# A change to a kernel

A Trainium2 kernel in raw Bass. Each change is traced through the code before it is run; then its result is given, and at the end why.

## The inputs

From the reference program:

~~~python
D_MODEL = 1024
BATCH = 1
SEQ = 1024
DEPTH = 1
RET_HEADS = 4
RET_DK = 64
RET_DV = 128
RET_QK = RET_HEADS * RET_DK
RET_V = RET_HEADS * RET_DV
CHUNK = 128
FOX_HEADS = 8
FOX_DH = 64
FOX_W = FOX_HEADS * FOX_DH
Q_BLOCK = 128
D_FF = -(-8 * D_MODEL // (3 * 256)) * 256
ROPE_BASE = 10000.0
EPS = 1e-6
IN_SIZES = (RET_QK, RET_QK, RET_V, RET_V, FOX_W, FOX_W, FOX_W, FOX_HEADS, D_MODEL, D_MODEL)
IN_COLS = sum(IN_SIZES)
ROPE_THETA = 10000.0
RMS_EPS = 1e-6
NEG_INF = -1e30
MLA_HEADS = 8
MLA_Q_RANK = 256
MLA_KV_RANK = 128
MLA_NOPE_DIM = 64
MLA_ROPE_DIM = 32
MLA_V_DIM = 64
MLA_QK_DIM = MLA_NOPE_DIM + MLA_ROPE_DIM
MLA_WIDTH = MLA_HEADS * MLA_V_DIM
DIL_CONFIGS = ((128, 1), (512, 4), (2048, 16))
DIL_GROUPS = len(DIL_CONFIGS)
DIL_HEADS_PER_GROUP = 8
DIL_HEAD_DIM = 64
DIL_HEADS = DIL_GROUPS * DIL_HEADS_PER_GROUP
DIL_QKV_WIDTH = DIL_HEADS * DIL_HEAD_DIM
DIL_WIDTH = DIL_HEADS_PER_GROUP * DIL_HEAD_DIM
IN_WIDTH = sum(IN_SPLITS)
def setup_inputs(seed=0):
    out = dict(first_inputs(seed))
    for name, value in second_inputs(seed + 1).items():
        if name != "x":
            out[name + "_2"] = value
    return out
def setup_inputs(seed=0):
    import zlib
    import numpy as np
    out = dict(_drawn_inputs(seed))
    spreads = {}
    factors = {'g_mix': 3.223,
     'g_ret_norm': 8.0,
     'g_fox_q': 8.0,
     'g_fox_k': 8.0,
     'g_ffn': 4.223,
     'attn_norm_g_2': 8.0,
     'b_gate_2': 22.437,
     'mla_q_norm_g_2': 8.0,
     'mla_kv_norm_g_2': 8.0,
     'final_norm_g_2': 2.669}
    for name, (base, spread) in spreads.items():
        noise = np.random.default_rng([zlib.crc32(name.encode()), seed]).standard_normal(out[name].shape)
        drawn = base * np.exp(spread * noise) if base else spread * noise
        out[name] = __import__('jax').numpy.asarray(drawn.astype(out[name].dtype))
    for name, factor in factors.items():
        out[name] = (out[name] * factor).astype(out[name].dtype)
    return out
~~~

## The kernel

This version passes the check below. Parts that the changes do not touch are left out, as marked.

~~~python
from contextlib import ExitStack
import numpy as np
import concourse.bass as bass
from concourse import mybir
F32 = mybir.dt.float32
F32R = mybir.dt.float32r
I32 = mybir.dt.int32
ACT = mybir.ActivationFunctionType
ALU = mybir.AluOpType
AX = mybir.AxisListType.X
P = 128
S = 1024
D = 1024
NT = S // P
# ... lines 15 to 130 left out
        elif what in ("v0", "v1"):
# ... lines 132 to 180 left out
    def did(self, ins, step):
        assert self.steps[self.n % self.per] == step, (step, self.steps[self.n % self.per])
        self.n += 1
        ins.then_inc(self.sem, 1)
    def wait(self, eng, step, i=0):
        eng.wait_ge(self.sem, self.at(step, i))
    def wait_before(self, eng, step, i=0):
        eng.wait_ge(self.sem, self.at(step, i) - self.per)
def flat(*parts):
    out = []
    for x in parts:
        out += [x] if isinstance(x, str) else list(x)
    return out
def build_two_blocks(nc, x, g_mix, b_forget, g_ret, g_fq, g_fk, g_ffn, pos, g_attn, b_gate,
                     g_mq, g_mkv, g_final, consts, stream, out, stop=None, dbg=None):
    root = ExitStack()
    with root:
# ... lines 198 to 209 left out
        ps = root.enter_context(nc.psum_tensor("ps", [P, 8, HALF], F32))
# ... lines 211 to 304 left out
        def feature_step(pe, u, k, bank, line, step, halves=(0, 1)):
# ... lines 306 to 316 left out
        def feature_block(pe, u, bank, line, step, after=None):
# ... lines 318 to 511 left out
        class Retention:
            LEAD = 2
            def __init__(self, scope):
                self.Z = sb("ret_z", [P, NT, HALF], F32, scope)
                self.Vh = sb("ret_vh", [P, NT, HALF], F32R, scope)
                self.Vl = sb("ret_vl", [P, NT, HALF], F32R, scope)
# ... lines 518 to 542 left out
                self.a = Line(sem("ret_act"), flat(
                    [f"z{t}" for t in ts], [f"vh{t}" for t in ts], "qkh0", "k2h0",
                    *[flat(f"sh{c}", [f"sg{c // 2}.0", f"sg{c // 2}.1"] if c % 2 else [], [f"qkh{c + 1}", f"k2h{c + 1}"] if c < last else [],
                           square(c - 1) if c else [], f"sth{c}" if c < last else [], f"o{c}") for c in ts], square(last)))
                self.v = Line(sem("ret_dve"), flat(
                    "a", "b", "c", "d", "o1", "o2", [f"vl{t}" for t in ts], "st0", "gam0", "gam1", "qkl0", "k2l0",
# ... lines 549 to 552 left out
                self.p = Line(sem("ret_pe"), flat(
                    [f"gz{t}" for t in ts], [f"gv{t}" for t in ts], "qk0",
# ... lines 555 to 564 left out
            def act(self, act):
# ... lines 566 to 573 left out
                for t in range(NT):
                    p.wait(act, f"gv{t}")
                    a.did(copy(self.Vh[:, t, :], ps[:, t, :]), f"vh{t}")
# ... lines 577 to 614 left out
            def dve(self, dve):
# ... lines 616 to 628 left out
                for t in range(NT):
                    a.wait(dve, f"vh{t}")
                    v.did(tt(self.Vl[:, t, :], ps[:, t, :], self.Vh[:, t, :], ALU.subtract), f"vl{t}")
# ... lines 632 to 700 left out
            def pe(self, pe, u0):
# ... lines 702 to 704 left out
                gemm_tokens(pe, k8, HALF, u0 + 8, lambda t: a.wait(pe, f"z{t}"), p, [f"gv{t}" for t in range(NT)])
# ... lines 706 to 708 left out
                vv = dict(h=self.Vh, l=self.Vl)
# ... lines 710 to 725 left out
                v.wait(pe, f"vl{NT - 1}")
# ... lines 727 to 784 left out
        class Streamed:
            HEADS, PROJ, MAX, OUT, LEAD, RING = 8, 2, 4, 6, 1, 2
            MAXIMA_FIRST = False
            def __init__(self, name, branch, units, start, scale, first, prep):
# ... lines 789 to 799 left out
                for s in self.slots:
# ... lines 801 to 811 left out
                    for line, names in zip((steps_a, steps_v, steps_p), prep(s)):
# ... lines 813 to 846 left out
            def alloc(self, scope):
                n = self.name
                self.Vh = sb(n + "_vh", [P, NT, self.HEADS, 65], F32R, scope)
                self.Vl = sb(n + "_vl", [P, NT, self.HEADS, 64], F32R, scope)
# ... lines 851 to 927 left out
            def pe(self, pe, u0):
# ... lines 929 to 936 left out
                        a.wait(pe, f"row{n}")
                        self.scores_first(pe, n)
                    pairs = self.score_pairs(n // 2, slice(P * kt.kt, P * kt.kt + P), slice(u.q0 + kt.at, u.q0 + HALF))
                    for q, (m, r) in enumerate(pairs):
                        ins = nc.tensor.matmul(self.scores(g), m, r, start=q == 0, stop=q == len(pairs) - 1)
                    if kt.mask is not None:
                        ins = nc.tensor.matmul(ps[:, g % self.RING, kt.at:kt.at + P], identr[:], kt.mask, start=False, stop=True, skip_group_check=True)
                    p.did(ins, f"st{g}")
                def second(s):
                    n, j = self.tiles[s]
                    u, kt, h = self.units[n], self.units[n].tiles[j], n // 2
                    if j == 0:
                        if n >= 2:
                            v.wait(pe, f"on{n - 2}")
                        else:
                            self.out_first(pe, n)
                    v.wait(pe, f"lo{s}")
                    final = j == len(u.tiles) - 1
                    hi, lo = self.PTh[:, s % self.RING, kt.at:HALF], self.PTl[:, s % self.RING, kt.at:HALF]
                    o = self.OUT + n % 2
                    nc.tensor.matmul(ps[0:65, o, kt.at:HALF], self.Vh[:, kt.kt, h, :], hi, start=j == 0, stop=False)
                    nc.tensor.matmul(ps[0:64, o, kt.at:HALF], self.Vl[:, kt.kt, h, :], hi, start=False, stop=False)
                    p.did(nc.tensor.matmul(ps[0:65, o, kt.at:HALF], self.Vh[:, kt.kt, h, :], lo, start=False, stop=final), f"pv{s}")
                for s in self.slots:
                    g = s + self.LEAD
                    late = 0 <= g < G and self.waits_for_row(g)
                    if 0 <= g < G and not late:
                        scores(g)
                    if 0 <= s < G:
                        second(s)
                    if late:
                        scores(g)
                    self.pe_prep(pe, s, u0)
                    for m, (n, t) in enumerate(self.maxima_at(s)):
                        u = self.units[n]
                        keys, mask = u.maxima[t]
                        if m == 0:
                            self.max_free(pe, f"mx{n}.{t}")
                        if n % 2 == 0 and t == 0:
                            self.max_operands(pe, n // 2)
                        for col in range(0, keys, HALF):
                            w, (bank, at) = min(HALF, keys - col), self.max_place(n, t)
                            bank += self.MAX + col // HALF
                            q, k = self.max_pair(n // 2, slice(u.q0 + P * t, u.q0 + P * t + P), slice(col, col + w))
                            ins = nc.tensor.matmul(ps[:, bank, at:at + w], q, k, start=True, stop=True)
                            if mask is not None and col + w == keys:
                                ins = nc.tensor.matmul(ps[:, bank, at + w - P:at + w], identr[:], mask, start=False, stop=True, skip_group_check=True)
                        p.did(ins, f"mx{n}.{t}")
                    for n in self.rows_at(s):
                        self.max_free(pe, f"r{n}")
                        for t in range(4):
                            ins = nc.tensor.matmul(ps[0:1, self.MAX, P * t:P * t + P], self.nm[:, n, t:t + 1], identr[:], start=True, stop=True)
                        p.did(ins, f"r{n}")
                    for n in self.ended(s - 2):
                        a.wait(pe, f"ev{n}")
                        for c in range(4):
                            ins = nc.tensor.transpose(ps[:, self.OUT + n % 2, c:c + 1], self.OS[64:65, n % 2, P * c:P * c + P], ident[64:65, 64:65])
                        p.did(ins, f"lt{n}")
                    for n in self.ended(s - 3):
                        v.wait(pe, f"rc{n}")
                        for c in range(4):
                            ins = nc.tensor.transpose(ps[0:64, self.OUT + n % 2, P * c:P * c + P], self.rinv[:, n % 2, c:c + 1].to_broadcast([P, 64]), ident[:])
                        p.did(ins, f"bc{n}")
        class Fox(Streamed):
            MX_AT, ROW_AT, NEWTON = ((-7, -6, -5, -4), (-1, -1, -1, 0)), (-2, 4), 3
            V_BANKS = (0, 1, 6, 7)
            STEPS = (2, 0, 1, 2, 2, 2, 2, 1, 1, 1, 2)
            def __init__(self, scope):
                ts = range(NT)
                self.causal_t = sb("fox_causal_t", [P, P], F32R, scope)
                units = [self.unit(qb) for qb in (1, 0)]
                self.V_ORDER = (2, 3, 0, 1, 4, 5, 6, 7)
                def prep(s):
                    at = lambda step, d: [f"{step}.{h}" for h in self.at(d, s)]
                    one = lambda slot, *steps: list(steps) if s == slot else []
                    return (flat(at("x", -13), at("sq", -12), one(-10, "ch"), one(-9, "w0", "w1"), at("e", -9), one(-8, "w2", "w3"),
                                 at("c", -8), one(-8, "ct0", "ct1"), at("qh", -7), at("kh", -6)),
                            flat(one(-12, *[f"carry{t}" for t in range(1, NT)], "cum", "nc"), at("sel", -12),
                                 *[at(x, -11) for x in flat("s", "half", "y0", *[[f"sq{j}", f"hf{j}", f"y{j + 1}"] for j in range(self.NEWTON)], "r")],
                                 at("mul", -10), one(-9, "cc0", "cc1"), one(-9, "wl0", "wl1"), one(-8, "wl2", "wl3"), at("ql", -3), at("kl", -2)),
# ... lines 1017 to 1024 stand in the diff
                self.X, self.SQ = sb("fox_x", [P, S], F32, scope), sb("fox_sq", [P, S], F32, scope)
                self.lf = sb("fox_lf", [P, 4, 64], F32, scope)
                self.carry = sb("fox_carry", [P, 64], F32, scope)
                self.bf = sb("fox_bf", [P, 8], F32, scope)
                self.ch = sb("fox_ch", [P, 64], F32R, scope)
                self.cc = sb("fox_cc", [P, NT, 8, 2], F32, scope)
                self.gcol = sb("fox_gcol", [P, 1], F32, scope)
                self.blk = sb("fox_blk", [P, 2], F32, scope)
                self.sel = sb("fox_sel", [P, 8], F32, scope)
                self.nw = sb("fox_nw", [P, 4, 16], F32, scope)
                self.loaded, self.causal_set, self.fixed = sem("fox_loaded"), sem("fox_causal_set"), sem("fox_fixed")
            def unit(self, qb):
                tiles = [KeyTile(k, max(0, P * (k - 4 * qb)), self.causal_t[:] if k >= 4 * qb else None) for k in range(4 * qb + 4)]
                return Unit(0, HALF * qb, HALF, tiles, [(P * (4 * qb + t + 1), causal_r[:]) for t in range(4)])
            def row(self, h, cols):
                return self.E[96:97, h % 2, cols]
            def score_pairs(self, h, keys, cols):
                b = h % 2
                return ((self.F[:, b, keys], self.G[:, b, cols]), (self.C[0:97, b, keys], self.E[0:97, b, cols]))
            def max_pair(self, h, q, k):
                return self.E[0:80, h % 2, q], self.C[0:80, h % 2, k]
            def projected(self):
                return ps[:, self.PROJ:self.PROJ + 2, :].rearrange("p a b -> p (a b)")
            def v_pair(self, T, b):
                return T[:, 2 * b:2 * b + 2, 4:8, 0:64]
            def v_bank(self, b):
                return ps[:, self.V_BANKS[b], :].rearrange("p (t h d) -> p t h d", t=2, h=4)
            def max_guests(self, s):
                one = lambda slot, *use: [use] if s == slot else []
                return (one(-13, "v", "tot", "cum") + [("v", f"sum.{h}", f"s.{h}") for h in self.at(-11, s)]
                        + [("v", f"spread.{h}", f"mul.{h}") for h in self.at(-10, s)] + one(-8, "a", "ct", "ct1"))
            def max_place(self, n, t):
                return ((0, 0), (0, P), (1, 0), (0, 0))[t] if n % 2 else (0, 0)
            def spread_out(self):
                return ps[:, self.MAX:self.MAX + 2, :].rearrange("p a b -> p (a b)")
            def act_first(self, act):
                a, v, p = self.a, self.v, self.p
                act.dma_start(self.bf[:], b_forget[0].partition_broadcast(P)).then_inc(self.loaded, 16)
                for half, g in ((0, g_fq), (1, g_fk)):
                    act.dma_start(self.gcol[64 * half:64 * half + 64, :], g.rearrange("a p -> p a"), allow_slow_non_contiguous=True).then_inc(self.loaded, 16)
                act.dma_start(self.sel[:], const("sel")).then_inc(self.loaded, 16)
                act.dma_start(self.SQ[:, 0:P], const("causal_t")).then_inc(self.loaded, 16)
# ... lines 1067 to 1075 stand in the diff
                a.wait(act, "e")
                a.did(nc.scalar.activation(self.lf[:, 2, :], self.lf[:, 2, :], ACT.Ln, bias=1.0), "ln")
                act.wait_ge(self.causal_set, 1)
            def act_prep(self, act, s):
                a, v, p = self.a, self.v, self.p
                copy = lambda out, x: nc.scalar.activation(out, x, ACT.Copy)
                for h in self.at(-13, s):
                    p.wait(act, f"g.{h}")
                    if h:
                        v.wait(act, f"kl.{h - 1}")
                    a.did(copy(self.X[:], self.projected()), f"x.{h}")
                for h in self.at(-12, s):
                    a.wait(act, f"x.{h}")
                    if h:
                        p.wait(act, f"spread.{h - 1}")
                    a.did(nc.scalar.activation(self.SQ[:], self.X[:], ACT.Square), f"sq.{h}")
                if s == -10:
                    v.wait(act, "nc")
                    a.did(copy(self.ch[:], self.lf[:, 0, :]), "ch")
                if s == -9:
                    p.wait(act, "gw")
                    for b in (0, 1):
                        a.did(copy(self.v_pair(self.Vh, b), self.v_bank(b)), f"w{b}")
                for h in self.at(-9, s):
                    v.wait(act, f"mul.{h}")
                    if h >= 2:
                        p.wait(act, f"st{self.per * h - 13}")
                    a.did(copy(self.E[0:64, h % 2, :], self.X[0:64, :]), f"e.{h}")
                if s == -8:
                    for b in (2, 3):
                        a.did(copy(self.v_pair(self.Vh, b), self.v_bank(b)), f"w{b}")
                for h in self.at(-8, s):
                    a.did(copy(self.C[0:64, h % 2, :], self.X[64:128, :]), f"c.{h}")
                if s == -8:
                    p.wait(act, "ct")
                    for b in range(2):
                        a.did(copy(self.C[64:80, b, :], ps[0:16, self.MAX:self.MAX + 2, :].rearrange("p a b -> p (a b)")), f"ct{b}")
                for h in self.at(-7, s):
                    a.did(copy(self.G[0:64, h % 2, :], self.X[0:64, :]), f"qh.{h}")
                for h in self.at(-6, s):
                    a.did(copy(self.F[64:128, h % 2, :], self.X[64:128, :]), f"kh.{h}")
# ... lines 1117 to 1122 stand in the diff
                    nc.vector.memset(to, x).then_inc(self.fixed, 1)
                dve.wait_ge(self.fixed, 7)
                nc.vector.memset(self.C[96:97, :, :].bitcast(F32), 1.0).then_inc(self.fixed, 1)
# ... lines 1126 to 1131 stand in the diff
                v.wait(dve, "y")
                v.did(ts(lf[:, 0, :], lf[:, 1, :], -1.0, None, ALU.mult), "ny")
# ... lines 1134 to 1142 stand in the diff
                v.did(nc.vector.memset(self.carry[:, 0:8], 0.0), "carry0")
            def dve_prep(self, dve, s):
                a, v, p = self.a, self.v, self.p
                tt, ts = nc.vector.tensor_tensor, nc.vector.tensor_scalar
                if s == -12:
                    p.wait(dve, "tot")
                    for t in range(1, NT):
                        v.wait(dve, f"carry{t - 1}")
                        v.did(tt(self.carry[:, 8 * t:8 * t + 8], self.carry[:, 8 * t - 8:8 * t], ps[:, self.MAX, 56 + 8 * t:64 + 8 * t], ALU.add), f"carry{t}")
                    v.wait(dve, f"carry{NT - 1}")
                    v.did(tt(self.lf[:, 2, :], self.carry[:], ps[:, self.MAX, 0:64], ALU.add), "cum")
                    v.wait(dve, "cum")
                    v.did(ts(self.lf[:, 0, :], self.lf[:, 2, :], -1.0, None, ALU.mult), "nc")
                var, seed, y, t = (self.nw[:, j, :] for j in range(4))
                stt = nc.vector.scalar_tensor_tensor
                def newton(j, h):
                    v.wait(dve, f"y{j}.{h}")
                    v.did(tt(t, y, y, ALU.mult), f"sq{j}.{h}")
                    v.wait(dve, f"sq{j}.{h}")
                    v.did(stt(t, t, -0.5, var, ALU.mult, ALU.mult), f"hf{j}.{h}")
                    v.wait(dve, f"hf{j}.{h}")
                    v.did(stt(y, t, 1.5, y, ALU.add, ALU.mult), f"y{j + 1}.{h}")
                for h in self.at(-12, s):
                    if h >= 2:
                        p.wait(dve, f"st{self.per * h - 13}")
                    v.did(nc.vector.tensor_copy(self.E[64:80, h % 2, :], self.sel[64:80, h:h + 1].to_broadcast([16, S])), f"sel.{h}")
                for h in self.at(-11, s):
                    p.wait(dve, f"sum.{h}")
                    v.did(ts(var, ps[:, self.MAX, 0:16], EPS, None, ALU.add), f"s.{h}")
                    v.wait(dve, f"s.{h}")
                    v.did(ts(seed.bitcast(I32), var.bitcast(I32), 1, None, ALU.logical_shift_right), f"half.{h}")
                    v.wait(dve, f"half.{h}")
                    v.did(ts(y.bitcast(I32), seed.bitcast(I32), -1, 1597463007, ALU.mult, ALU.add), f"y0.{h}")
                    for j in range(self.NEWTON):
                        newton(j, h)
                    v.wait(dve, f"y{self.NEWTON}.{h}")
                    v.did(nc.vector.tensor_copy(self.SQ[:].rearrange("p (a b) -> p a b", b=64), y.unsqueeze(2).to_broadcast([P, 16, 64])), f"r.{h}")
                for h in self.at(-10, s):
                    p.wait(dve, f"spread.{h}")
                    v.did(nc.vector.scalar_tensor_tensor(self.X[:], self.X[:], self.gcol[:, 0:1], self.spread_out(), ALU.mult, ALU.mult), f"mul.{h}")
                if s == -9:
                    a.wait(dve, "ch")
                    x = lambda T: T.rearrange("p (t h) -> p t h", h=8)
                    v.did(nc.vector.tensor_copy(self.cc[:, :, :, 0], x(self.ch[:].bitcast(F32))), "cc0")
                    v.did(tt(self.cc[:, :, :, 1], x(self.lf[:, 0, :]), x(self.ch[:].bitcast(F32)), ALU.subtract), "cc1")
                for slot, banks in ((-9, (0, 1)), (-8, (2, 3))):
                    for b in banks if s == slot else ():
                        a.wait(dve, f"w{b}")
                        v.did(tt(self.v_pair(self.Vl, b), self.v_bank(b), self.v_pair(self.Vh, b), ALU.subtract), f"wl{b}")
                for h in self.at(-3, s):
                    a.wait(dve, f"qh.{h}")
                    v.did(tt(self.G[64:128, h % 2, :], self.X[0:64, :], self.G[0:64, h % 2, :], ALU.subtract), f"ql.{h}")
                for h in self.at(-2, s):
                    a.wait(dve, f"kh.{h}")
                    v.did(tt(self.F[0:64, h % 2, :], self.X[64:128, :], self.F[64:128, h % 2, :], ALU.subtract), f"kl.{h}")
            def pe_first(self, pe, u0):
                gemm_tokens(pe, [[(k, 0)] for k in range(KT)], 264, u0, lambda t: ret.v.wait(pe, f"ot{t // 4}.{t % 4}"), self.p, [f"gv{t}" for t in range(NT)])
                pe.wait_ge(self.causal_set, 1)
                pe.wait_ge(self.fixed, 8)
            def project(self, pe, s, u0):
                a, v, p = self.a, self.v, self.p
                for h in range(self.HEADS):
                    o = s - (-9 if h == 1 else self.per * h - 24)
                    steps = (2,) * 8 if h == 1 else self.STEPS
                    if 0 <= o < len(steps):
                        for n in range(sum(steps[:o]), sum(steps[:o + 1])):
                            if n == 0:
                                if h:
# ... lines 1211 to 1216 stand in the diff
                self.project(pe, s, u0)
                if s == -13:
                    self.max_free(pe, "tot")
                    p.did(nc.tensor.matmul(ps[:, self.MAX, 0:64], upper, self.lf[:, 1, :], start=True, stop=True), "cum")
                    p.did(nc.tensor.matmul(ps[:, self.MAX, 64:128], ones, self.lf[:, 1, :], start=True, stop=True), "tot")
                for h in self.at(-11, s):
                    self.max_free(pe, f"sum.{h}")
                    a.wait(pe, f"sq.{h}")
                    for t in range(NT):
                        ins = nc.tensor.matmul(ps[:, self.MAX, 2 * t:2 * t + 2], self.SQ[:, P * t:P * t + P], self.blk[:], start=True, stop=True)
                    p.did(ins, f"sum.{h}")
                for h in self.at(-10, s):
                    self.max_free(pe, f"spread.{h}")
                    v.wait(pe, f"r.{h}")
                    for t in range(NT):
                        ins = nc.tensor.transpose(ps[:, self.MAX + t // 4, P * (t % 4):P * (t % 4) + P], self.SQ[:, P * t:P * t + P], ident[:])
                    p.did(ins, f"spread.{h}")
                if -13 <= s <= -10:
                    j = s + 13
                    use_unit(pe, u0 + 10 + j)
                    for k in (2 * j, 2 * j + 1):
                        c = 256 * (k % 2)
                        for t in range(NT):
                            for q, (x, w) in enumerate(((hth, wh), (hth, wl), (htl, wh))):
                                ins = nc.tensor.matmul(ps[:, self.V_BANKS[t // 2], 256 * (t % 2):256 * (t % 2) + 256], x[:, k, P * t:P * t + P], w[:, j % 2, c:c + 256],
                                                       start=k == 0 and q == 0 and t % 2 == 0, stop=k == KT - 1 and q == 2, skip_group_check=True)
                                if k % 2 == 0 and t == 0 and q == 0:
                                    ins.then_inc(begun, 1)
                    if j == 3:
                        p.did(ins, "gw")
                if s == -8:
                    self.max_free(pe, "ct")
                    v.wait(pe, "cc1")
                    for t in range(NT):
                        ins = nc.tensor.transpose(ps[0:16, self.MAX + t // 4, P * (t % 4):P * (t % 4) + P], self.cc[:, t].rearrange("p h c -> p (h c)"), ident[:])
                    p.did(ins, "ct")
            def max_first(self, pe):
                self.v.wait(pe, "ls")
            def max_operands(self, pe, h):
                self.a.wait(pe, f"c.{h}")
                self.v.wait(pe, f"sel.{h}")
            def scores_first(self, pe, n):
                if n == 0:
                    self.v.wait(pe, "wl3")
                if n % 2 == 0:
                    self.v.wait(pe, f"kl.{n // 2}")
            def out_first(self, pe, n):
                self.v.wait(pe, "wl3")
        class Merge:
            ORDER = ("g1a", "s2x2", "s1x1", "s3x3", "g2c", "s4d", "u2x4")
            BANK = dict(g1a=0, s2x2=1, s1x1=2, s3x3=1, g2c=0, s4d=2, u2x4=1)
            RAW = dict(g1a=0, g2c=1, u2x4=3)
            SUM = dict(s1x1=0, s2x2=1, s3x3=2, s4d=3)
            PAIRS = KT - LEAD
            def __init__(self, name, scope, branches, bias, blocks, begins):
                self.name, self.bias, self.br, self.blocks, self.begins = name, bias, branches, blocks, begins
                with ExitStack() as over:
                    self.W = sb(name + "_raw", [P, 2, 4, HALF], F32, over)
                    self.Wh = sb(name + "_wh", [P, 7, HALF], F32R, over)
                    sb(name + "_pad0", [P, HALF], F32, over)
                    self.sums = sb(name + "_sums", [P, 4, HALF], F32, over)
                    self.fx, self.Xh, self.Xl = {}, {}, {}
                    def low_of(x):
                        with ExitStack() as full:
                            self.fx[x] = sb(f"{name}_{x}", [P, 4, HALF], F32, full)[:]
                        self.Xl[x] = sb(f"{name}_{x}l", [P, 4, HALF], F32R, over)
                    low_of("x3")
                    self.Wl = sb(name + "_wl", [P, 7, HALF], F32R, over)
                    sb(name + "_pad1", [P, HALF], F32, over)
                    for x in ("x2", "x1"):
                        self.Xh[x] = sb(f"{name}_{x}h", [P, 4, HALF], F32R, over)
                        low_of(x)
                    sb(name + "_gates", [P, 4 * S], F32, over)
                    self.c1 = sb(name + "_c1", [P, HALF], F32, over)
                    self.u = sb(name + "_u", [P, HALF], F32, over)
                    sb(name + "_pad2", [P, 16], F32, over)
                    self.Xh["x3"] = sb(f"{name}_x3h", [P, 4, HALF], F32R, over)
                self.OTh = sb(name + "_oth", [P, 8, S], F32R, scope)
                self.OTl = sb(name + "_otl", [P, 8, S], F32R, scope)
                self.M = sb(name + "_m", [P, KT, S], F32, scope)
# ... lines 1297 to 1461 left out
                def tt(out, x, y, step, op=ALU.subtract):
                    v.did(nc.vector.tensor_tensor(out, x, y, op), step)
# ... lines 1464 to 1828 left out
                def tt(out, x, y, step, op=ALU.subtract):
                    v.did(nc.vector.tensor_tensor(out, x, y, op), step)
# ... lines 1831 to 2820 left out
        class Latents(Streamed):
# ... lines 2822 to 2824 left out
            def __init__(self, scope, lat, ahead):
                self.lat, self.ahead = lat, ahead
                units = [Unit(0, HALF * qb, HALF, [KeyTile(k, 0) for k in range(NT)], [(S, None)] * 4) for qb in range(2)]
                def prep(s):
# ... lines 2829 to 2838 left out
                super().__init__("mla", 2, units, -7, MLA_SCALE, first, prep)
# ... lines 2840 to 2883 left out
            def values_high(self, act, j):
                self.p.wait(act, f"v{j}")
                for b in range(4):
                    self.a.did(nc.scalar.activation(self.v_pair(self.Vh, j, b), self.v_made(j, b), ACT.Copy), f"w{j}.{b}")
# ... lines 2888 to 2928 left out
            def dve_first(self, dve):
# ... lines 2930 to 2934 left out
                nc.vector.memset(self.Vh[:, :, :, 64].bitcast(F32), 1.0).then_inc(self.fixed, 1)
# ... lines 2936 to 2946 left out
            def values_low(self, dve, j):
                for b in range(4):
                    self.a.wait(dve, f"w{j}.{b}")
                    self.v.did(nc.vector.tensor_tensor(self.v_pair(self.Vl, j, b), self.v_made(j, b), self.v_pair(self.Vh, j, b), ALU.subtract), f"wl{j}.{b}")
# ... lines 2951 to 3092 left out
        class Dilated:
            HEADS, SLOTS, RING, LEAD = 8, 10, (2, 3, 0), 2
            PAIRS0 = ((0, 7), (1, 2), (3, 4), (5, 6))
            def __init__(self, scope):
# ... lines 3097 to 3102 left out
                self.Vh = sb("dil_vh", [P, 24, 2, 65], F32R, scope)
                self.Vl = sb("dil_vl", [P, 24, 2, 64], F32R, scope)
# ... lines 3105 to 3125 left out
                def prep_a(s):
                    return flat(thirds(s, 0, "vh"), split(s, 0, first + rest), f"x{s}.1", split(s, 1, first), f"x{s}.2", split(s, 1, rest), thirds(s, 1, "vh"),
                                split(s, 2, first + rest), f"sz{s}", f"row{s}", f"rw{s}", f"table{s}")
                def prep_v(s):
                    one = lambda g: [f"t2{s}.{g}", f"add{s}.{g}"]
                    norm = lambda w: [f"{w}{s - 1}"] if s else []
                    return flat(thirds(s, 0, "vl"), one(0), norm("rc"), f"ql{s}.0", f"kl{s}.0", norm("on"), f"t1{s}.1", one(1),
                                f"t1{s}.2", [f"mx{s}.{m}" for m in maxima[:4]], f"nr{s}", one(2), f"nc{s}", f"ql{s}.1", f"kl{s}.1", thirds(s, 1, "vl"),
                                [f"mx{s}.{m}" for m in maxima[4:]], f"mn{s}", f"ql{s}.2", [f"gt{s}"] if s < 7 else [])
                def between(s, n):
                    return flat({2: f"r2{s}", 3: f"kl{s}.2", 6: thirds(s, 2, "vl"), 7: [f"t1{s + 1}.0"] if s < 7 else []}.get(n, []))
                def gated(s):
                    return [f"mx{s}.{m}" for m in maxima[:4]] + [f"cl{s}", f"z{s}"]
                self.a = Line(sem("dil_act"), flat(
                    [f"zv1.{t}" for t in range(NT)], [f"tab{b}" for b in range(4)],
                    [f"zv2.{t}" for t in range(NT)], "x0.0", prep_a(0),
                    *[flat([f"x{s + 1}.0"] if s < 7 else [], *[[f"hi{s}.{n}", f"p{s}.{n}"] + (thirds(s, 2, "vh") if n == 5 else []) for n in N], f"ev{s}",
# ... lines 3143 to 3223 left out
            def act(self, act):
# ... lines 3225 to 3239 left out
                for g in (1, 2):
                    for t in range(NT):
                        p.wait(act, f"gv{g}.{t}")
# ... lines 3243 to 3272 left out
                def v_load(s, q):
                    if s % 2 == 0:
                        if q:
                            v.wait(act, f"vl{s // 2}.{q - 1}")
# ... lines 3277 to 3279 left out
                def v_high(s, q):
                    if s % 2 == 0:
# ... lines 3282 to 3284 left out
                        a.did(nc.scalar.activation(self.Vh[:, 8 * q:8 * q + 8, :, 0:64],
                                                   self.sz[:].rearrange("p (k h d) -> p k h d", k=8, h=2), ACT.Copy), f"vh{s // 2}.{q}")
                def prepare(s):
# ... lines 3288 to 3293 left out
                    elif self.gates_there(s):
                        v.wait(act, f"vl{s // 2}.2")
# ... lines 3296 to 3306 left out
                    if s % 2 == 0 or s == 7:
                        v.wait(act, f"vl{s // 2}.{2 if s == 7 else 1}")
# ... lines 3309 to 3353 left out
            def dve(self, dve):
# ... lines 3355 to 3360 left out
                nc.vector.memset(self.Vh[:, :, :, 64].bitcast(F32), 1.0).then_inc(self.fixed, 1)
# ... lines 3362 to 3399 left out
                def v_low(s, q):
                    if s % 2 == 0:
                        a.wait(dve, f"vh{s // 2}.{q}")
                        v.did(tt(self.Vl[:, 8 * q:8 * q + 8, :, :], self.sz[:].rearrange("p (k h d) -> p k h d", k=8, h=2),
                                 self.Vh[:, 8 * q:8 * q + 8, :, 0:64], ALU.subtract), f"vl{s // 2}.{q}")
# ... lines 3405 to 3413 left out
                def prepare(s):
# ... lines 3415 to 3444 left out
                    v.did(tt(self.nm[:, 0:8], self.nm[:, 0:8], self.nc[:], ALU.min), f"mn{s}")
# ... lines 3446 to 3490 left out
            def pe(self, pe, u0, fill):
                a, v, p = self.a, self.v, self.p
                k8 = [[(k, 0)] for k in range(KT)]
                gv = lambda j: [f"gv{j}.{t}" for t in range(NT)]
                gemm_tokens(pe, k8, HALF, u0, lambda t: None, p, gv(1), made=1)
# ... lines 3496 to 3502 left out
                gemm_tokens(pe, k8, HALF, u0 + 8, lambda t: a.wait(pe, f"tab{t}" if t < 4 else f"zv1.{t}"), p, gv(2))
# ... lines 3504 to 3539 left out
                def maxima(s, k):
# ... lines 3541 to 3554 left out
                    v.wait(pe, f"mn{s}")
# ... lines 3556 to 3587 left out
                def second(s, n):
                    sl, hh = self.slots[n], s % 2
                    v.wait(pe, f"lo{s}.{n}")
                    for tile, at in sl.tiles:
                        k = self.v_tile(sl.g, tile)
                        vh, vl = self.Vh[:, k, hh, :], self.Vl[:, k, hh, :]
                        parts = self.pieces(sl.g, tile, at)
                        hi, lo = self.PTh[:, n % 3, :], self.PTl[:, n % 3, :]
                        for out, cols, first in parts:
                            nc.tensor.matmul(out(65), vh, cols(hi), start=first, stop=True, skip_group_check=True)
                        for out, cols, first in parts:
                            nc.tensor.matmul(out(64), vl, cols(hi), start=False, stop=True, skip_group_check=True)
                        for out, cols, first in parts:
                            ins = nc.tensor.matmul(out(65), vh, cols(lo), start=False, stop=True, skip_group_check=True)
# ... lines 3602 to 3615 left out
                for s in range(self.HEADS):
# ... lines 3617 to 3629 left out
                    if s % 2 == 0:
                        v.wait(pe, f"vl{s // 2}.1")
                    for n in range(self.SLOTS):
                        if n == 8 and s % 2 == 0:
                            v.wait(pe, f"vl{s // 2}.2")
# ... lines 3635 to 3836 left out
~~~

## The check

Each version is built for the chip and then run in the instruction-level simulator with its race detector on. The run must end, and the outputs must be finite and agree with the reference within bounds. A version can fail by a data race, a semaphore race, a deadlock, NaN or inf, wrong values, a read of memory that it has not written, or a refusal by the build. The simulator fills memory that was never written with NaN and refuses most reads of bytes that still belong to an earlier tile.

## Change 1, to the kernel above

~~~diff
--- before.py
+++ after.py
@@ -1017,8 +1017,8 @@
                             flat([f"g.{h}" for h in range(self.HEADS) if s == (-2 if h == 1 else self.per * h - 14)],
                                  one(-13, "cum", "tot"), at("sum", -11), at("spread", -10), one(-10, "gw"), one(-8, "ct")))
                 super().__init__("fox", 1, units, -24, 1.0,
-                                 (flat("f", [f"vh{t}" for t in self.V_ORDER], "e", "ln"),
-                                  flat("gq", "y", "ny", "ab", "mn", [f"vl{t}" for t in self.V_ORDER], "ls", "carry0"), [f"gv{t}" for t in ts]), prep)
+                                 (flat([f"vh{t}" for t in self.V_ORDER[0:2]], "f", [f"vh{t}" for t in self.V_ORDER[2:]], "e", "ln"),
+                                  flat("gq", [f"vl{t}" for t in self.V_ORDER[0:2]], "y", "ny", "ab", "mn", [f"vl{t}" for t in self.V_ORDER[2:]], "ls", "carry0"), [f"gv{t}" for t in ts]), prep)
                 self.alloc(scope)
                 f = lambda name: sb("fox_" + name, [P, 2, S], F32R, scope)
                 self.E, self.C, self.F, self.G = f("e"), f("c"), f("f"), f("g")
@@ -1067,9 +1067,12 @@
                 act.wait_ge(self.loaded, 80)
                 nc.scalar.activation(self.causal_t[:], self.SQ[:, 0:P], ACT.Copy).then_inc(self.causal_set, 1)
                 act.wait_ge(self.fixed, 8)
-                p.wait(act, f"gv{NT - 1}")
-                a.did(nc.scalar.activation(self.lf[:, 0, :].rearrange("p (t h) -> p t h", h=8), ps[:, :, 256:264], ACT.Copy), "f")
                 for t in self.V_ORDER:
+                    if t == self.V_ORDER[0]:
+                        p.wait(act, f"gv{max(self.V_ORDER[0:2])}")
+                    elif t == self.V_ORDER[2]:
+                        p.wait(act, f"gv{NT - 1}")
+                        a.did(nc.scalar.activation(self.lf[:, 0, :].rearrange("p (t h) -> p t h", h=8), ps[:, :, 256:264], ACT.Copy), "f")
                     a.did(nc.scalar.activation(self.Vh[:, t, 0:4, 0:64], ps[:, t, 0:256].rearrange("p (h d) -> p h d", h=4), ACT.Copy), f"vh{t}")
                 v.wait(act, "ab")
                 a.did(nc.scalar.activation(self.lf[:, 2, :], self.lf[:, 2, :], ACT.Exp, scale=-1.0), "e")
@@ -1117,6 +1120,10 @@
             def dve_first(self, dve):
                 a, v, p = self.a, self.v, self.p
                 tt, ts = nc.vector.tensor_tensor, nc.vector.tensor_scalar
+                def first_low(tiles):
+                    for t in tiles:
+                        a.wait(dve, f"vh{t}")
+                        v.did(tt(self.Vl[:, t, 0:4, :], ps[:, t, 0:256].rearrange("p (h d) -> p h d", h=4), self.Vh[:, t, 0:4, 0:64], ALU.subtract), f"vl{t}")
                 for n, (to, x) in enumerate(((self.E[64:97, :, :].bitcast(F32), 0.0), (self.C[64:97, :, :].bitcast(F32), 0.0),
                                              (self.Vh[:, :, :, 64].bitcast(F32), 1.0), (self.blk[0:64, 0:1], 1.0 / 64), (self.blk[64:128, 0:1], 0.0),
                                              (self.blk[0:64, 1:2], 0.0), (self.blk[64:128, 1:2], 1.0 / 64))):
@@ -1126,6 +1133,7 @@
                 dve.wait_ge(self.loaded, 80)
                 v.did(ts(self.gcol[0:64, :], self.gcol[0:64, :], QSCALE, None, ALU.mult), "gq")
                 lf = self.lf
+                first_low(self.V_ORDER[0:2])
                 a.wait(dve, "f")
                 v.did(tt(lf[:, 1, :].rearrange("p (t h) -> p t h", h=8), lf[:, 0, :].rearrange("p (t h) -> p t h", h=8),
                          self.bf[:].unsqueeze(1).to_broadcast([P, NT, 8]), ALU.add), "y")
@@ -1134,9 +1142,7 @@
                 v.wait(dve, "ny")
                 v.did(tt(lf[:, 2, :], lf[:, 1, :], lf[:, 0, :], ALU.max), "ab")
                 v.did(ts(lf[:, 3, :], lf[:, 1, :], 0.0, None, ALU.min), "mn")
-                for t in self.V_ORDER:
-                    a.wait(dve, f"vh{t}")
-                    v.did(tt(self.Vl[:, t, 0:4, :], ps[:, t, 0:256].rearrange("p (h d) -> p h d", h=4), self.Vh[:, t, 0:4, 0:64], ALU.subtract), f"vl{t}")
+                first_low(self.V_ORDER[2:])
                 a.wait(dve, "ln")
                 v.wait(dve, "mn")
                 v.did(tt(lf[:, 1, :], lf[:, 3, :], lf[:, 2, :], ALU.subtract), "ls")
@@ -1211,6 +1217,7 @@
                                     a.wait(pe, f"x.{h - 1}")
                                 else:
                                     v.wait(pe, "vl3")
+                                    a.wait(pe, "f")
                             feature_step(pe, u0 + (12 + 2 * h if h else 8), n // 2, self.PROJ, p, f"g.{h}", (n % 2,))
             def pe_prep(self, pe, s, u0):
                 a, v, p = self.a, self.v, self.p
~~~

### Trace

1. The diff, hunk by hunk.
- Line tables: the ACT head becomes vh2, vh3, f, vh0, vh1, vh4..vh7, e, ln. The DVE head becomes gq, vl2, vl3, y, ny, ab, mn, vl0, vl1, vl4..vl7, ls, carry0.
- `act_first`: the first two `Vh` copies move ahead of the `gv7` wait and of the `f` copy, behind a wait for `gv3`.
- `dve_first`: a helper `first_low` writes `Vl[:, t, 0:4, :]` from `ps[:, t, 0:256]` and `Vh`.
- `dve_first`: tiles 2 and 3 now run before the wait for `f`.
- `dve_first`: the remaining six tiles replace the old loop.
- `project`: `a.wait(pe, "f")` is added before head 0's first write to banks 2 and 3.

2. Do the step tables agree with the code? `did` asserts the order. ACT at t=2 waits `gv3` and emits vh2, then vh3. At t=0, which is `V_ORDER[2]`, it waits `gv7`, emits f, then vh0. At t=1, 4, 5, 6 and 7 neither branch fires. Then come e and ln. DVE emits gq, vl2, vl3, y, ny, ab, mn, the six others, ls and carry0. Both match. Each head keeps its length (11 for ACT; 15 for DVE), so later prep values do not shift.

3. Counts: vh2=1, vh3=2, f=3, vh0=4 and vh7=9. For DVE: gq=1, vl2=2, vl3=3, y=4, and vl7=13. Each line's semaphore is raised by its own engine through `did`, so a wait for 3 on ACT's line names `f`.

4. Is `gv3` enough for banks 2 and 3? The PE step list is gv0..gv7 in order, and `max((2,3))` is 3. The Trainium skill's TensorE page says matmuls complete in program order, so gv3 reached implies banks 0..3 had their final matmul. The body of `gemm_tokens` is left out, but Retention already takes bank t on `gv{t}` alone. PE may still write banks 4..7 while ACT reads 2 and 3: different banks, hence no collision.

5. Could the early `Vh` write land on bytes still used by retention? ACT still has `act.wait_ge(self.fixed, 8)` before the loop. The eight increments come from DVE memsets, one of them over `Vh[:, :, :, 64]`, so DVE has already touched this tensor before the copies. Retention's full tail is not printed, but no newly removed wait stands between that memset and the copy except `gv7`, whose extra PE work reads the stationary and moving operands of the projection, not `fox_vh`. No fault shows there.

6. Operands: `Vh[:, t, 0:4, 0:64]` is 4 by 64 and the PSUM slice is 256 columns viewed the same way. `Vl` has 64 columns per head. The DVE subtract has one PSUM input and one SBUF input, within the limit of one PSUM tensor input. The expressions are those of the old loop. `first_low` closes over `tt`, `a` and `v`, all defined above it.

7. Does the new order block itself? DVE waits vh2 and vh3 before y. ACT needs gv3 and fixed 8, and DVE raised the eighth before reaching `first_low`. f needs gv7 only. DVE's y then needs f, and ACT's wait for "ab" follows all its Vh copies, none of which waits on DVE. PE's gv steps do not wait on the new steps. There is no cycle.

8. The PE side of banks 2 and 3. Head 0's first feature step writes `PROJ`=2, so banks 2 and 3. Their readers are vh2, vh3, vl2, vl3 and f, whose operand `ps[:, :, 256:264]` spans all eight banks. Formerly vl3 came after f through vh3. Now vl3=3 can be reached before f, and the added `a.wait(pe, "f")` closes that gap. The first guest of the `MAX` banks uses `max_first`, which waits "ls", after vl7; the V projection into banks 0, 1, 6 and 7 begins at slot -13, behind "cum", whose operand is `lf[:, 1, :]` from ls.

9. Values of y, ny, ab, mn and ls: y waits f, ny waits y, ab waits ny, and ls waits ln and mn. Reads of `lf` stay behind their writers.

10. Now the neighbours on ACT and DVE. After vh3, ACT waits only gv7 and issues f, reading columns 256:264 of every bank, 2 and 3 included. Meanwhile DVE takes vl2 after vh2 and vl3 after vh3, reading columns 0:256 of banks 2 and 3. Is f ordered with vl2 or vl3? f waits on no DVE step after `fixed`, and vl2/vl3 wait only for vh2=1 and vh3=2, both before f=3. Neither direction is ordered.

11. Did the old code have this pair? f was complete before vh2, and vl2 waited vh2, so f never stood beside a DVE read. In the other printed pairs ACT is on one bank while DVE is on another: vh3 beside vl2, w1 beside wl0. The new pair breaks that discipline.

12. Do two reads count? The skill's PSUM page says ScalarE and VectorE accesses to one bank and one 32-partition quadrant at once raise `PSUM_COLLISION`, reads against reads included, even at disjoint columns. Both accesses here cover all 128 partitions.

13. Can they meet in time? If gv7 is already up when vh3 ends, f and vl3 start together after vh3, both on bank 3. If PE still needs several tiles, vl3 may finish first. That is timing, not a wait. A checker that looks only for accesses with a writer, or only at real overlap, could let it through.

14. Weighing. Order tables, counts, deadlock, PE reuse and operand legality close. One fault remains: ACT's f against DVE's vl2/vl3 in banks 2 and 3, unordered. It would be met first as a PSUM bank conflict. No wrong value or NaN is expected before it. The doubt is whether the detector treats read against read as a conflict. The forecast is a bank race, held with moderate confidence.

Verdict before the run: it fails with a data race (chance of passing: 42 in 100).

### Result

The version failed with a data race.

~~~text
PsumBankConflict: PSUM bank conflict (core 0): Activation READ(ps) and the earlier DVE READ(ps) both use PSUM bank 2, partitions 0-31, and nothing orders them: the earlier instruction is DVE instruction #271 and engine Activation is only synchronized with DVE instructions through #269.
Prior Instruction I-5381 : DVE TensorTensor wait:S[fox_act]>=1 out=[dt.float32r@fox_vl_set+1024:[[4096, 128], [1, 256]]] in=[dt.float32@ps_set+1024:[[4096, 128], [1, 256]], dt.float32r@fox_vh_set+1040:[[4160, 128], [65, 4], [1, 64]]] op=AluOpType.subtract  update:S[fox_dve]++1
Current Instruction I-818 : ACT Activation wait:S[fox_pe]>=8 out=[dt.float32@fox_lf_set:[[256, 128], [1, 64]]] in=[dt.float32@ps_set+256:[[4096, 128], [512, 8], [1, 8]], 0, 1, 0] func=ActivationFunctionType.Copy  update:S[fox_act]++1
~~~

## Trying a fix

Step 10 found this fault. I-818 is `f`, waiting only for `gv7` (`fox_pe`>=8). I-5381 is `vl2`: `fox_act`>=1 is `vh2`, and `ps` offset 1024 = 2 * 512 starts bank 2. `f` must wait for `vl3`, covering banks 2 and 3.

~~~diff
--- before.py
+++ after.py
@@ -1072,4 +1072,5 @@
                         p.wait(act, f"gv{max(self.V_ORDER[0:2])}")
                     elif t == self.V_ORDER[2]:
+                        v.wait(act, f"vl{self.V_ORDER[1]}")
                         p.wait(act, f"gv{NT - 1}")
                         a.did(nc.scalar.activation(self.lf[:, 0, :].rearrange("p (t h) -> p t h", h=8), ps[:, :, 256:264], ACT.Copy), "f")
~~~

ACT's `f` now follows DVE count 3, so `vl2` and `vl3` have left banks 2 and 3. DVE reaches that count after `vh3`, which precedes `f`, so no cycle forms; its next increment, `y`, waits for `f`. No table or count changes. Later reads `vl0` and the rest follow `f` through their `vh` waits. The remaining risk is a second fault behind the first, in left-out code that relied on the later `vl3`; it looks small. Chance of passing: 88 in 100.

The patched version passed the check.

The pass confirms that `v.wait(act, f"vl{self.V_ORDER[1]}")` orders `f` after both early subtracts without a deadlock; the patched version was not run on a chip. This cures the fault. It gives up the overlap of `f`, and of the ACT copies behind it, with vl2 and vl3, while neither tile waits for `gv7`. The printed lines show no other place to mend.

## Why change 1 failed

The Trainium skill's PSUM page gives the deciding rule: two engines on one bank and quadrant at once raise `PSUM_COLLISION`, reads against reads and disjoint columns included, and colliding readers mostly get wrong data. A chip would be harmed whenever the two overlap. Before the change, `f` ran ahead of every `vh`, so every `vl` followed it through its `vh` wait.

The trace in hindsight. Step 10 decided it, and steps 11 and 12, which supply the old protection and the read-against-read rule, hold. Step 13 has `f` and vl3 start together once vh3 ends, but vl3 also stands behind vl2 in DVE's queue, so `f` can meet vl2 first; the message names that pair, which step 10 had listed as well. The result settles the doubt of steps 13 and 14: the checker does object to two reads that nothing orders. Step 4 leaned partly on the left-out body of `gemm_tokens`, and step 5 left retention's tail unseen; the patched version's pass showed no fault at either place.

To carry over. When a copy out of PSUM is moved ahead of an access that spans several banks, check that the other engine's accesses to the same banks and 32-partition quadrants are still ordered with that access, even where both only read and their columns are disjoint.
